# Layout changes between token-major and feature-major moved from TensorE transposes to VectorE block transposes plus SBUF-to-SBUF DMAs (projections, mixer, residual streams, up-projection)

A Trainium2 kernel in Tile, reviewed for correctness before it was run.

## The reference

~~~python
import math
import jax, jax.numpy as jnp
from jax import lax
import numpy as np
D_MODEL = 2048
BATCH = 1
SEQ = 256
DEPTH = 1
N_MEM = 256
DA_HEAD_DIM = 64
DA_WIDTH = D_MODEL // 2
DA_HEADS = DA_WIDTH // (2 * DA_HEAD_DIM)
DA_ROT_DIM = DA_HEAD_DIM // 4
SB_HEAD_DIM = 128
SB_WIDTH = D_MODEL // 2
SB_HEADS = SB_WIDTH // SB_HEAD_DIM
XA_HEADS = 4
XA_HEAD_DIM = 128
XA_WIDTH = XA_HEADS * XA_HEAD_DIM
D_FF = 256 * ((8 * D_MODEL // 3 + 255) // 256)
CONV_WIDTH = 3
ROPE_THETA = 500000.0
Q_BLOCK = 128
EPS = 1e-6
IN_WIDTHS = (DA_WIDTH, DA_WIDTH, DA_WIDTH, SB_WIDTH, SB_WIDTH, SB_WIDTH, D_MODEL, D_MODEL)
N_IN = 3 * DA_WIDTH + 3 * SB_WIDTH + 2 * D_MODEL
kernel_name = "hybrid_diffattn_stickbreaking_gated_block"
def rms_norm(x, g):
    xf = x.astype(jnp.float32)
    y = xf * lax.rsqrt(jnp.mean(xf * xf, axis=-1, keepdims=True) + EPS)
    return (y * g.astype(jnp.float32)).astype(x.dtype)
def rope_tables(seq, rot_dim):
    inv = ROPE_THETA ** (-jnp.arange(0, rot_dim, 2, dtype=jnp.float32) / rot_dim)
    ang = jnp.arange(seq, dtype=jnp.float32)[:, None] * inv[None, :]
    return jnp.cos(ang), jnp.sin(ang)
def partial_rope(x, cos, sin):
    half = cos.shape[-1]
    shape = (1, x.shape[1]) + (1,) * (x.ndim - 3) + (half,)
    c = cos.reshape(shape).astype(x.dtype)
    s = sin.reshape(shape).astype(x.dtype)
    x1, x2, xp = x[..., :half], x[..., half:2 * half], x[..., 2 * half:]
    return jnp.concatenate([x1 * c - x2 * s, x1 * s + x2 * c, xp], axis=-1)
def split_columns(z, widths):
    outs, start = [], 0
    for w in widths:
        outs.append(z[..., start:start + w])
        start += w
    return outs
def differential_attention(q, k, v, lam):
    b, s, h, _, d = q.shape
    nb = s // Q_BLOCK
    scale = d ** -0.5
    qh = q.transpose(0, 2, 3, 1, 4)
    qblk = qh.reshape(b, h, 2, nb, Q_BLOCK, d).transpose(3, 0, 1, 2, 4, 5)
    kh = k.transpose(0, 2, 3, 1, 4)
    vh = v.transpose(0, 2, 1, 3)
    key_pos = jnp.arange(s)
    def block(args):
        qi, i = args
        q_pos = i * Q_BLOCK + jnp.arange(Q_BLOCK)
        sc = jnp.einsum('bhmqd,bhmkd->bhmqk', qi, kh).astype(jnp.float32) * scale
        causal = key_pos[None, :] <= q_pos[:, None]
        p = jax.nn.softmax(jnp.where(causal, sc, -jnp.inf), axis=-1)
        a = p[:, :, 0] - lam * p[:, :, 1]
        return jnp.einsum('bhqk,bhkv->bhqv', a.astype(vh.dtype), vh)
    o = lax.map(block, (qblk, jnp.arange(nb)))
    return o.transpose(1, 0, 3, 2, 4).reshape(b, s, h, 2 * d)
def stick_breaking_attention(q, k, v):
    b, s, h, d = q.shape
    nb = s // Q_BLOCK
    scale = d ** -0.5
    qh = q.transpose(0, 2, 1, 3)
    qblk = qh.reshape(b, h, nb, Q_BLOCK, d).transpose(2, 0, 1, 3, 4)
    kh = k.transpose(0, 2, 1, 3)
    vh = v.transpose(0, 2, 1, 3)
    key_pos = jnp.arange(s)
    def block(args):
        qi, i = args
        q_pos = i * Q_BLOCK + jnp.arange(Q_BLOCK)
        z = jnp.einsum('bhqd,bhkd->bhqk', qi, kh).astype(jnp.float32) * scale
        strict = key_pos[None, :] < q_pos[:, None]
        log_beta = jax.nn.log_sigmoid(z)
        log_1m_beta = jnp.where(strict, jax.nn.log_sigmoid(-z), 0.0)
        tail = lax.cumsum(log_1m_beta, axis=log_1m_beta.ndim - 1, reverse=True) - log_1m_beta
        a = jnp.where(strict, jnp.exp(log_beta + tail), 0.0)
        return jnp.einsum('bhqk,bhkd->bhqd', a.astype(vh.dtype), vh)
    o = lax.map(block, (qblk, jnp.arange(nb)))
    return o.transpose(1, 0, 3, 2, 4).reshape(b, s, h, d)
def parallel_mixer(h, w_in, lambda_q1, lambda_k1, lambda_q2, lambda_k2, da_subln_g,
                   w_proj_a, w_proj_b, w_out, cos, sin, lam_init):
    b, s, _ = h.shape
    z = h @ w_in
    qa, ka, va, qb, kb, vb, ga, gb = split_columns(z, IN_WIDTHS)
    qa = partial_rope(qa.reshape(b, s, DA_HEADS, 2, DA_HEAD_DIM), cos, sin)
    ka = partial_rope(ka.reshape(b, s, DA_HEADS, 2, DA_HEAD_DIM), cos, sin)
    va = va.reshape(b, s, DA_HEADS, 2 * DA_HEAD_DIM)
    lq1, lk1 = lambda_q1.astype(jnp.float32), lambda_k1.astype(jnp.float32)
    lq2, lk2 = lambda_q2.astype(jnp.float32), lambda_k2.astype(jnp.float32)
    lam = jnp.exp(jnp.sum(lq1 * lk1)) - jnp.exp(jnp.sum(lq2 * lk2)) + lam_init
    oa = differential_attention(qa, ka, va, lam)
    oa = (rms_norm(oa, da_subln_g) * (1.0 - lam_init)).reshape(b, s, DA_WIDTH)
    ob = stick_breaking_attention(qb.reshape(b, s, SB_HEADS, SB_HEAD_DIM),
                                  kb.reshape(b, s, SB_HEADS, SB_HEAD_DIM),
                                  vb.reshape(b, s, SB_HEADS, SB_HEAD_DIM)).reshape(b, s, SB_WIDTH)
    merged = jax.nn.sigmoid(ga) * (oa @ w_proj_a) + jax.nn.sigmoid(gb) * (ob @ w_proj_b)
    return merged @ w_out
def memory_cross_attention(h, mem_n, w_xq, w_xkv, w_xo):
    b, s, _ = h.shape
    m = mem_n.shape[1]
    q = (h @ w_xq).reshape(b, s, XA_HEADS, XA_HEAD_DIM)
    kv = mem_n @ w_xkv
    k = kv[..., :XA_WIDTH].reshape(b, m, XA_HEADS, XA_HEAD_DIM)
    v = kv[..., XA_WIDTH:].reshape(b, m, XA_HEADS, XA_HEAD_DIM)
    sc = jnp.einsum('bshd,bmhd->bhsm', q, k).astype(jnp.float32) * (XA_HEAD_DIM ** -0.5)
    p = jax.nn.softmax(sc, axis=-1)
    o = jnp.einsum('bhsm,bmhd->bshd', p.astype(v.dtype), v).reshape(b, s, XA_WIDTH)
    return o @ w_xo
def causal_depthwise_conv(u, w, bias):
    c = u.shape[-1]
    y = lax.conv_general_dilated(u, w[:, None, :].astype(u.dtype), window_strides=(1,),
                                 padding=((CONV_WIDTH - 1, 0),),
                                 dimension_numbers=('NWC', 'WIO', 'NWC'),
                                 feature_group_count=c)
    return y + bias.astype(u.dtype)
def conv_ffn(h, w_up, conv_w, conv_b, w_down):
    u = causal_depthwise_conv(h @ w_up, conv_w, conv_b)
    gate, val = u[..., :D_FF], u[..., D_FF:]
    return (jax.nn.silu(gate) * val) @ w_down
def setup_inputs(seed: int = 0) -> dict:
    key = jax.random.key(seed)
    ks = jax.random.split(key, 24)
    def nrm(k, shape, scale):
        return jax.random.normal(k, shape, dtype=jnp.float32) * scale
    def gain(k, shape):
        return 1.0 + nrm(k, shape, 0.01)
    L, D = DEPTH, D_MODEL
    return {
        "x": nrm(ks[0], (BATCH, SEQ, D), 1.0),
        "mem": nrm(ks[1], (BATCH, N_MEM, D), 1.0),
        "norm_mix_g": gain(ks[2], (L, D)),
        "w_in": nrm(ks[3], (L, D, N_IN), D ** -0.5),
        "lambda_q1": nrm(ks[4], (L, DA_HEAD_DIM), 0.1),
        "lambda_k1": nrm(ks[5], (L, DA_HEAD_DIM), 0.1),
        "lambda_q2": nrm(ks[6], (L, DA_HEAD_DIM), 0.1),
        "lambda_k2": nrm(ks[7], (L, DA_HEAD_DIM), 0.1),
        "da_subln_g": gain(ks[8], (L, 2 * DA_HEAD_DIM)),
        "w_proj_a": nrm(ks[9], (L, DA_WIDTH, D), DA_WIDTH ** -0.5),
        "w_proj_b": nrm(ks[10], (L, SB_WIDTH, D), SB_WIDTH ** -0.5),
        "w_out": nrm(ks[11], (L, D, D), D ** -0.5),
        "norm_x_g": gain(ks[12], (L, D)),
        "norm_mem_g": gain(ks[13], (L, D)),
        "w_xq": nrm(ks[14], (L, D, XA_WIDTH), D ** -0.5),
        "w_xkv": nrm(ks[15], (L, D, 2 * XA_WIDTH), D ** -0.5),
        "w_xo": nrm(ks[16], (L, XA_WIDTH, D), XA_WIDTH ** -0.5),
        "norm_ffn_g": gain(ks[17], (L, D)),
        "w_up": nrm(ks[18], (L, D, 2 * D_FF), D ** -0.5),
        "conv_w": nrm(ks[19], (L, CONV_WIDTH, 2 * D_FF), CONV_WIDTH ** -0.5),
        "conv_b": nrm(ks[20], (L, 2 * D_FF), 0.01),
        "w_down": nrm(ks[21], (L, D_FF, D), D_FF ** -0.5),
        "final_norm_g": gain(ks[22], (D,)),
    }
def reference(x, mem, norm_mix_g, w_in, lambda_q1, lambda_k1, lambda_q2, lambda_k2,
              da_subln_g, w_proj_a, w_proj_b, w_out, norm_x_g, norm_mem_g, w_xq, w_xkv,
              w_xo, norm_ffn_g, w_up, conv_w, conv_b, w_down, final_norm_g):
    cos, sin = rope_tables(x.shape[1], DA_ROT_DIM)
    for l in range(DEPTH):
        lam_init = 0.8 - 0.6 * math.exp(-0.3 * l)
        x = x + parallel_mixer(rms_norm(x, norm_mix_g[l]), w_in[l],
                               lambda_q1[l], lambda_k1[l], lambda_q2[l], lambda_k2[l],
                               da_subln_g[l], w_proj_a[l], w_proj_b[l], w_out[l],
                               cos, sin, lam_init)
        x = x + memory_cross_attention(rms_norm(x, norm_x_g[l]), rms_norm(mem, norm_mem_g[l]),
                                       w_xq[l], w_xkv[l], w_xo[l])
        x = x + conv_ffn(rms_norm(x, norm_ffn_g[l]), w_up[l], conv_w[l], conv_b[l], w_down[l])
    return rms_norm(x, final_norm_g)
_drawn_inputs = setup_inputs
def setup_inputs(seed=0):
    import zlib
    import numpy as np
    out = dict(_drawn_inputs(seed))
    spreads = {}
    factors = {'norm_mix_g': 6.318,
     'lambda_k1': 4.245,
     'lambda_q2': 4.492,
     'da_subln_g': 8.0,
     'norm_x_g': 8.0,
     'norm_mem_g': 8.0,
     'norm_ffn_g': 8.0,
     'conv_b': 8.0,
     'final_norm_g': 5.656}
    for name, (base, spread) in spreads.items():
        noise = np.random.default_rng([zlib.crc32(name.encode()), seed]).standard_normal(out[name].shape)
        drawn = base * np.exp(spread * noise) if base else spread * noise
        out[name] = __import__('jax').numpy.asarray(drawn.astype(out[name].dtype))
    for name, factor in factors.items():
        out[name] = (out[name] * factor).astype(out[name].dtype)
    return out
~~~

## The kernel before

This version passed the check below.

~~~python
import math
from contextlib import ExitStack
import concourse.bass as bass
import concourse.tile as tile
from concourse import mybir
from concourse._compat import with_exitstack
from concourse.masks import make_identity
F32 = mybir.dt.float32
F32R = mybir.dt.float32r
AF = mybir.ActivationFunctionType
ALU = mybir.AluOpType
AX = mybir.AxisListType.X
PSUM = bass.MemoryType.PSUM
P = 128
S = 256
NT = S // P
D = 2048
KD = D // P
FF = 5632
KF = FF // P
U = 512
KB = 4
EPS = 1e-6
NEG = -1e30
LAM_INIT = 0.8 - 0.6 * math.exp(-0.3 * 0)
ROT = 16
HALF = ROT // 2
_PC = {}
_off = 0
for _n, _w in (
    ("g_x", KD), ("g_mem", KD), ("g_ffn", KD),
    ("cw", 3 * 2 * KF), ("cb", 2 * KF), ("g_sub", 1), ("lam", 4 * 64),
    ("rc", NT * ROT), ("rs", NT * ROT),
):
    _PC[_n] = (_off, _off + _w)
    _off += _w
NPC = _off
@with_exitstack
def hybrid_layer(ctx: ExitStack, tc: tile.TileContext, x, xT, mem, memT, gmix, par, gfin,
                 w_in, w_pa, w_pb, w_out, w_xq, w_xkv, w_xo, w_up, w_dn, out):
    nc = tc.nc
    cst = ctx.enter_context(tc.tile_pool(name="cst", bufs=1))
    wr_p = ctx.enter_context(tc.tile_pool(name="wr", bufs=3))
    ws_p = ctx.enter_context(tc.tile_pool(name="ws", bufs=3))
    b4 = ctx.enter_context(tc.tile_pool(name="b4", bufs=34))
    wk = ctx.enter_context(tc.tile_pool(name="wk", bufs=7))
    st = ctx.enter_context(tc.tile_pool(name="st", bufs=4))
    ps_mm = ctx.enter_context(tc.tile_pool(name="ps_mm", bufs=4, space=PSUM))
    ps_sm = ctx.enter_context(tc.tile_pool(name="ps_sm", bufs=4, space=PSUM))
    gm = cst.tile([P, KD], F32, name="gm")
    nc.scalar.dma_start(out=gm, in_=gmix)
    pc = cst.tile([P, NPC], F32, name="pc")
    def col(name, i=None, n=1):
        if name == "g_mix":
            return gm[:, i:i + n]
        a, b = _PC[name]
        return pc[:, a:b] if i is None else pc[:, a + i:a + i + n]
    ident = cst.tile([P, P], F32, name="ident")
    make_identity(nc, ident)
    mhalf = cst.tile([P, 8], F32, name="mhalf")
    nc.gpsimd.memset(mhalf, -0.5)
    ones = cst.tile([P, S], F32, name="ones")
    nc.gpsimd.memset(ones, 1.0)
    mask_le = cst.tile([P, P], F32, name="mask_le")
    mask_lt = cst.tile([P, P], F32, name="mask_lt")
    for m, base in ((mask_le, 0), (mask_lt, -1)):
        nc.gpsimd.memset(m, 0.0)
        nc.gpsimd.affine_select(out=m, in_=m, compare_op=ALU.is_ge, fill=NEG, base=base,
                                pattern=[[-1, P]], channel_multiplier=1)
    clock = [0]
    tasks = []
    def spawn(gen, delay=0):
        tasks.append([clock[0] + delay, gen])
    def tick(most=2):
        clock[0] += 1
        for t in [t for t in tasks if t[0] <= clock[0]][:most]:
            try:
                t[0] = clock[0] + next(t[1])
            except StopIteration:
                tasks.remove(t)
    def drain():
        while tasks:
            tick(len(tasks))
    def act_tile(name):
        return b4.tile([P, 2, 2, S], F32R, tag="b4", name=name)
    def chunk_tile(name, shape):
        return b4.tile(shape, F32, tag="b4", name=name)
    def sm_tile(name):
        return ps_sm.tile([P, U], F32, tag="sm", name=name)
    def split(dst, src, gains=None):
        if gains is None:
            nc.scalar.copy(out=dst[:, 0], in_=src)
            nc.vector.tensor_tensor(out=dst[:, 1], in0=src, in1=dst[:, 0].bitcast(F32),
                                    op=ALU.subtract)
            return
        for j in range(2):
            nc.scalar.activation(out=dst[:, 0, j], in_=src[:, j], func=AF.Copy, scale=gains[j])
            nc.vector.scalar_tensor_tensor(out=dst[:, 1, j], in0=src[:, j], scalar=gains[j],
                                           in1=dst[:, 0, j].bitcast(F32),
                                           op0=ALU.mult, op1=ALU.subtract)
    def transposed(dst, src, n, name, gains=None):
        for h in range(2):
            pt = sm_tile(f"{name}_tp").rearrange("p (j s) -> p j s", j=2)
            for j in range(2):
                for t in range(NT):
                    c = (2 * h + j) * P
                    nc.tensor.transpose(out=pt[:, j, t * P:(t + 1) * P],
                                        in_=src[:, t, c:c + P], identity=ident)
            k0 = 4 * n + 2 * h
            dst[k0 // 2] = act_tile(f"{name}_{h}")
            split(dst[k0 // 2], pt, None if gains is None else [gains(k0), gains(k0 + 1)])
        yield 0
    def sumsq(dst, src):
        junk = wk.tile([P, U], F32, tag="w2", name="junk")
        nc.scalar.activation(out=junk[:, :src.shape[-1]], in_=src, func=AF.Square, accum_out=dst)
    def rstd(ss, n, width, name):
        tot = st.tile([P, n], F32, name=f"{name}_t", tag="st_t")
        nc.vector.tensor_reduce(out=tot, in_=ss, op=ALU.add, axis=AX)
        nc.vector.tensor_scalar(out=tot, in0=tot, scalar1=1.0 / width, scalar2=EPS,
                                op0=ALU.mult, op1=ALU.add)
        r = st.tile([P, n], F32, name=name, tag=name, bufs=1)
        nc.gpsimd.tensor_tensor(out=r, in0=tot, in1=mhalf[:, :n], op=ALU.pow)
        return r
    def scaled(r, c, name):
        o = st.tile([P, NT], F32, name=name, tag=name, bufs=1)
        nc.vector.tensor_scalar(out=o, in0=r, scalar1=c, scalar2=None, op0=ALU.mult)
        return o
    def split_w(src, n, hi_tile, lo_tile):
        hi, lo = hi_tile[:, 0:n, :], lo_tile[:, 0:n, :]
        nc.scalar.copy(out=hi, in_=src)
        nc.vector.tensor_tensor(out=lo, in0=src, in1=hi.bitcast(F32), op=ALU.subtract)
        return hi, lo
    def mm3(out, a, b, start=True, stop=True):
        nc.tensor.matmul(out, lhsT=a[0], rhs=b[0], start=start, stop=False)
        nc.tensor.matmul(out, lhsT=a[0], rhs=b[1], start=False, stop=False)
        nc.tensor.matmul(out, lhsT=a[1], rhs=b[0], start=False, stop=stop)
    def multiply(ps, xs, hi, lo, kt, j, t, last):
        xt = xs[kt // 2]
        mm3(ps, [xt[:, c, kt % 2, t * P:(t + 1) * P] for c in range(2)], (hi[:, j, :], lo[:, j, :]),
            kt == 0, last)
    def product(xs, w, u, kt_n, name, pieces=None, before=None, heap=False):
        ps = [ps_mm.tile([P, U], F32, tag="mm", name=f"{name}_mm{t}") for t in range(NT)]
        k0 = 0
        for n in pieces or [KB] * (kt_n // KB):
            if before:
                before(k0)
            if heap:
                raw = chunk_tile(f"{name}_raw", [P, 2, U])[:, 0:n, :]
            else:
                raw = wr_p.tile([P, KB, U], F32, tag="raw", name=f"{name}_raw")[:, 0:n, :]
            k4 = k0 % KB
            nc.sync.dma_start(out=raw, in_=w[u, k0 // KB].rearrange("p (k c) -> p k c", k=KB)[:, k4:k4 + n])
            for h in range(0, n, 2):
                m = min(2, n - h)
                hi, lo = split_w(raw[:, h:h + m, :], m,
                                 ws_p.tile([P, 2, U], F32R, tag="whi", name=f"{name}_hi"),
                                 ws_p.tile([P, 2, U], F32R, tag="wlo", name=f"{name}_lo"))
                for j in range(m):
                    kt = k0 + h + j
                    for t in range(NT):
                        multiply(ps[t], xs, hi, lo, kt, j, t, kt == kt_n - 1)
                if (k0 + h) % 2 == 0 or m == 1 and kt % 2:
                    tick()
            k0 += n
        return ps
    def load_split(src, gains, i, name):
        r = chunk_tile(f"{name}_raw{i}", [P, 2, S])
        nc.sync.dma_start(out=r, in_=src[:, 2 * i:2 * i + 2, :])
        a = act_tile(f"{name}{i}")
        split(a, r, [col(gains, 2 * i), col(gains, 2 * i + 1)])
        return a
    def input_sumsq(src, ss, n, name):
        c = chunk_tile(f"{name}_c{n}", [P, NT, U])
        nc.sync.dma_start(out=c, in_=src[n])
        for t in range(NT):
            sumsq(ss[:, t, n:n + 1], c[:, t, :])
    nc.scalar.preload_act_table_set("natural_log_exp_and_others")
    def rope(z, t):
        v = z.rearrange("p (m d) -> p m d", d=64)
        a = wk.tile([P, 8, ROT], F32, tag="rope", name="rope_a", bufs=2)
        b = wk.tile([P, 8, ROT], F32, tag="rope", name="rope_b", bufs=2)
        c = col("rc", t * ROT, ROT).unsqueeze(1).broadcast_to([P, 8, ROT])
        s = col("rs", t * ROT, ROT).unsqueeze(1).broadcast_to([P, 8, ROT])
        nc.gpsimd.tensor_tensor(out=a, in0=v[:, :, 0:ROT], in1=c, op=ALU.mult)
        nc.gpsimd.tensor_tensor(out=b[:, :, 0:HALF], in0=v[:, :, HALF:ROT], in1=s[:, :, 0:HALF],
                                op=ALU.mult)
        nc.gpsimd.tensor_tensor(out=b[:, :, HALF:ROT], in0=v[:, :, 0:HALF], in1=s[:, :, HALF:ROT],
                                op=ALU.mult)
        nc.gpsimd.tensor_tensor(out=v[:, :, 0:ROT], in0=a, in1=b, op=ALU.add)
    def proj_T2(ps, r, name):
        dst = [None, None]
        z = chunk_tile(f"{name}_z", [P, NT, U])
        for t in range(NT):
            nc.scalar.activation(out=z[:, t], in_=ps[t], func=AF.Copy, scale=r[:, t:t + 1])
        spawn(transposed(dst, z, 0, name), 2)
        return dst
    def proj_T(ps, r, name, rotate=False):
        dst = chunk_tile(name, [P, 4, S])
        zs = []
        for t in range(NT):
            z = wk.tile([P, U], F32, tag="w2", name=f"{name}_z")
            nc.scalar.activation(out=z, in_=ps[t], func=AF.Copy, scale=r[:, t:t + 1])
            if rotate:
                rope(z, t)
            zs.append(z)
        def rest():
            for t in range(NT):
                pt = sm_tile(f"{name}_tp")
                for h in range(4):
                    nc.tensor.transpose(out=pt[:, h * P:(h + 1) * P],
                                        in_=zs[t][:, h * P:(h + 1) * P], identity=ident)
                nc.vector.tensor_copy(out=dst[:, :, t * P:(t + 1) * P],
                                      in_=pt.rearrange("p (h s) -> p h s", h=4))
            yield 0
        spawn(rest(), 2)
        return dst
    def proj_n(ps, r, name):
        dst = chunk_tile(name, [P, NT, U])
        for t in range(NT):
            nc.scalar.activation(out=dst[:, t, :], in_=ps[t], func=AF.Copy, scale=r[:, t:t + 1])
        return dst
    def attn_T(a, name):
        pt = sm_tile(f"{name}_tp")
        nc.tensor.transpose(out=pt[:, 0:P], in_=a[0][:, 0:P], identity=ident)
        nc.tensor.transpose(out=pt[:, P:2 * P], in_=a[1][:, 0:P], identity=ident)
        nc.tensor.transpose(out=pt[:, 2 * P:3 * P], in_=a[1][:, P:2 * P], identity=ident)
        aT = wk.tile([P, 3 * P], F32, tag="w2", name=f"{name}_aT")
        nc.vector.tensor_copy(out=aT, in_=pt[:, 0:3 * P])
        return aT
    oaT = [None] * 4
    def diff_head(h):
        qT, kT, v, hh = qa[h // 4], ka[h // 4], va[h // 4], h % 4
        at = (slice(0, P), slice(P, 3 * P))
        sc = [sm_tile(f"sa{m}") for m in range(2)]
        nm = st.tile([P, 2, NT], F32, tag="nm", name="nm")
        for m in range(2):
            for i in range(NT):
                nc.tensor.matmul(sc[m][:, at[i]], lhsT=qT[m * 64:(m + 1) * 64, hh, i * P:(i + 1) * P],
                                 rhs=kT[m * 64:(m + 1) * 64, hh, 0:(i + 1) * P], start=True, stop=True)
            dg = sc[m].rearrange("p (i k) -> p i k", i=2)[:, :, 0:P]
            nc.vector.tensor_tensor(out=dg, in0=dg, in1=mask_le.unsqueeze(1).broadcast_to([P, 2, P]),
                                    op=ALU.add)
            for i in range(NT):
                nc.vector.tensor_reduce(out=nm[:, m, i:i + 1], in_=sc[m][:, at[i]], op=ALU.max,
                                        axis=AX, negate=True)
        p = [wk.tile([P, 3 * P], F32, tag="w2", name=f"pa{m}") for m in range(2)]
        sm = st.tile([P, 2, NT], F32, tag="sm", name="sm")
        for m in range(2):
            for i in range(NT):
                nc.scalar.activation(out=p[m][:, at[i]], in_=sc[m][:, at[i]], func=AF.Exp,
                                     bias=nm[:, m, i:i + 1], scale=1.0, accum_out=sm[:, m, i:i + 1])
        nc.vector.reciprocal(out=sm, in_=sm)
        nc.vector.tensor_scalar(out=sm[:, 1], in0=sm[:, 1], scalar1=nlam, scalar2=None, op0=ALU.mult)
        aw = []
        for i in range(NT):
            nc.vector.tensor_scalar(out=p[0][:, at[i]], in0=p[0][:, at[i]], scalar1=sm[:, 0, i:i + 1],
                                    scalar2=None, op0=ALU.mult)
            nc.vector.scalar_tensor_tensor(out=p[0][:, at[i]], in0=p[1][:, at[i]],
                                           scalar=sm[:, 1, i:i + 1], in1=p[0][:, at[i]],
                                           op0=ALU.mult, op1=ALU.add)
            aw.append(p[0][:, at[i]])
        yield 2
        aT = attn_T(aw, "da")
        yield 1
        vc = slice(hh * P, (hh + 1) * P)
        po = sm_tile("oa").rearrange("p (t d) -> p t d", d=P)
        nc.tensor.matmul(po[:, 0], lhsT=aT[:, 0:P], rhs=v[:, 0, vc], start=True, stop=True)
        nc.tensor.matmul(po[:, 1], lhsT=aT[:, P:2 * P], rhs=v[:, 0, vc], start=True, stop=False)
        nc.tensor.matmul(po[:, 1], lhsT=aT[:, 2 * P:3 * P], rhs=v[:, 1, vc], start=False, stop=True)
        ss = st.tile([P, NT, 1], F32, tag="ss_o", name="ss_o")
        for t in range(NT):
            sumsq(ss[:, t], po[:, t])
        tot = st.tile([P, NT], F32, tag="st_o", name="st_o")
        nc.vector.tensor_scalar(out=tot, in0=ss[:, :, 0], scalar1=1.0 / P, scalar2=EPS,
                                op0=ALU.mult, op1=ALU.add)
        ro = st.tile([P, NT], F32, tag="ro", name="ro")
        nc.gpsimd.tensor_tensor(out=ro, in0=tot, in1=mhalf[:, :NT], op=ALU.pow)
        o = wk.tile([P, NT, P], F32, tag="w2", name="o")
        for t in range(NT):
            nc.vector.tensor_scalar(out=o[:, t], in0=po[:, t], scalar1=ro[:, t:t + 1], scalar2=None,
                                    op0=ALU.mult)
        yield 2
        pt = sm_tile("oaT")
        for t in range(NT):
            nc.tensor.transpose(out=pt[:, t * P:(t + 1) * P], in_=o[:, t], identity=ident)
        j = h % 2
        if oaT[h // 2] is None:
            oaT[h // 2] = act_tile(f"oaT{h // 2}")
        dst = oaT[h // 2]
        nc.scalar.activation(out=dst[:, 0, j], in_=pt[:, 0:S], func=AF.Copy, scale=gsub)
        nc.vector.scalar_tensor_tensor(out=dst[:, 1, j], in0=pt[:, 0:S], scalar=gsub,
                                       in1=dst[:, 0, j].bitcast(F32), op0=ALU.mult,
                                       op1=ALU.subtract)
    obT = [None] * 4
    def stick_pair(g):
        aw = [[], []]
        for i in range(NT):
            K = (i + 1) * P
            ps = sm_tile("sb")
            z = ps.rearrange("p (m k) -> p m k", m=2)
            for m in range(2):
                h = 2 * g + m
                nc.tensor.matmul(z[:, m, 0:K], lhsT=qb[h // 4][:, h % 4, i * P:(i + 1) * P],
                                 rhs=kb[h // 4][:, h % 4, 0:K], start=True, stop=True)
            dg = z[:, :, i * P:K]
            nc.vector.tensor_tensor(out=dg, in0=dg, in1=mask_lt.unsqueeze(1).broadcast_to([P, 2, P]),
                                    op=ALU.add)
            l = wk.tile([P, 2, S], F32, tag="w2", name="lb")
            nc.scalar.activation(out=l[:, :, 0:K], in_=z[:, :, 0:K], func=AF.Abs)
            nc.scalar.activation(out=l[:, :, 0:K], in_=l[:, :, 0:K], func=AF.Exp, scale=-1.0)
            nc.scalar.activation(out=l[:, :, 0:K], in_=l[:, :, 0:K], func=AF.Ln, bias=1.0)
            nc.vector.scalar_tensor_tensor(out=l[:, :, 0:K], in0=z[:, :, 0:K], scalar=0.0,
                                           in1=l[:, :, 0:K], op0=ALU.max, op1=ALU.add)
            c = wk.tile([P, 2, S], F32, tag="w2", name="cb")
            for m in range(2):
                nc.vector.tensor_tensor_scan(out=c[:, m, 0:K][:, ::-1], data0=ones[:, 0:K],
                                             data1=l[:, m, 0:K][:, ::-1], initial=0.0,
                                             op0=ALU.mult, op1=ALU.add)
            nc.vector.tensor_tensor(out=c[:, :, 0:K], in0=z[:, :, 0:K], in1=c[:, :, 0:K],
                                    op=ALU.subtract)
            a = wk.tile([P, 2, S], F32, tag="w2", name="ab")
            nc.scalar.activation(out=a[:, :, 0:K], in_=c[:, :, 0:K], func=AF.Exp)
            for m in range(2):
                aw[m].append(a[:, m, :])
        yield 3
        aT = [attn_T(aw[m], "sb") for m in range(2)]
        yield 1
        po = sm_tile("ob").rearrange("p (m s) -> p m s", m=2)
        for m in range(2):
            h = 2 * g + m
            v, vc = vb[h // 4], slice((h % 4) * P, (h % 4 + 1) * P)
            nc.tensor.matmul(po[:, m, 0:P], lhsT=v[:, 0, vc], rhs=aT[m][:, 0:P], start=True, stop=True)
            nc.tensor.matmul(po[:, m, P:S], lhsT=v[:, 0, vc], rhs=aT[m][:, P:2 * P], start=True, stop=False)
            nc.tensor.matmul(po[:, m, P:S], lhsT=v[:, 1, vc], rhs=aT[m][:, 2 * P:3 * P], start=False,
                             stop=True)
        obT[g] = act_tile(f"obT{g}")
        split(obT[g], po)
    hT = []
    def load_h(k0):
        while len(hT) < min(KD, k0 + 2) // 2:
            hT.append(load_split(xT, "g_mix", len(hT), "hT"))
    def unit(u, name, **kw):
        return product(hT, w_in, u, KD, name, **kw)
    def chain(stage, items):
        for i in items:
            yield from stage(i)
            yield 1
    def first(k0):
        load_h(k0)
        if k0 == 6:
            nc.sync.dma_start(out=pc, in_=par)
    r0ss = st.tile([P, NT, 4], F32, name="r0_ss", tag="st_ss")
    pq = unit(0, "qa0", pieces=[1, 1] + [2] * 7, before=first, heap=True)
    lamp = st.tile([P, 2, 64], F32, name="lamp", bufs=1)
    lv = col("lam").rearrange("p (m i d) -> p m i d", m=2, i=2)
    nc.vector.tensor_tensor(out=lamp, in0=lv[:, :, 0, :], in1=lv[:, :, 1, :], op=ALU.mult)
    lams = st.tile([P, 2], F32, name="lams", bufs=1)
    nc.vector.tensor_reduce(out=lams, in_=lamp, op=ALU.add, axis=AX)
    nc.scalar.activation(out=lams, in_=lams, func=AF.Exp)
    nlam = cst.tile([P, 1], F32, name="nlam")
    nc.vector.tensor_tensor(out=nlam, in0=lams[:, 0:1], in1=lams[:, 1:2], op=ALU.subtract)
    nc.vector.tensor_scalar(out=nlam, in0=nlam, scalar1=LAM_INIT, scalar2=-1.0,
                            op0=ALU.add, op1=ALU.mult)
    gsub = cst.tile([P, 1], F32, name="gsub")
    nc.vector.tensor_scalar(out=gsub, in0=col("g_sub"), scalar1=1.0 - LAM_INIT, scalar2=None,
                            op0=ALU.mult)
    pk = unit(2, "ka0", before=lambda k0: input_sumsq(x, r0ss, k0 // KB, "r0"))
    r0 = rstd(r0ss, NT, D, "r0")
    r0a = scaled(r0, 64 ** -0.5, "r0a")
    r0b = scaled(r0, 128 ** -0.5, "r0b")
    qa, ka, va, qb, kb, vb = ([None, None] for _ in range(6))
    for i in range(2):
        qa[i] = proj_T(unit(i, f"qa{i}") if i else pq, r0a, f"qaT{i}", True)
        ka[i] = proj_T(unit(2 + i, f"ka{i}") if i else pk, r0, f"kaT{i}", True)
        va[i] = proj_n(unit(4 + i, f"va{i}"), r0, f"va{i}")
        spawn(chain(diff_head, (4 * i, 4 * i + 2)))
        spawn(chain(diff_head, (4 * i + 1, 4 * i + 3)), 2)
    for i in range(2):
        qb[i] = proj_T(unit(6 + i, f"qb{i}"), r0b, f"qbT{i}")
        kb[i] = proj_T(unit(8 + i, f"kb{i}"), r0, f"kbT{i}")
        vb[i] = proj_n(unit(10 + i, f"vb{i}"), r0, f"vb{i}")
        spawn(chain(stick_pair, (2 * i, 2 * i + 1)))
    gates = [proj_n(unit(u, f"g{u}"), r0, f"gate{u}") for u in range(12, 20)]
    assert not tasks
    mT = [None] * 8
    for n in range(4):
        ga, gb = gates[n], gates[4 + n]
        for g in (ga, gb):
            nc.scalar.activation(out=g, in_=g, func=AF.Sigmoid)
        pa = product(oaT, w_pa, n, 8, f"pa{n}")
        pb = product(obT, w_pb, n, 8, f"pb{n}")
        for t in range(NT):
            nc.vector.tensor_tensor(out=ga[:, t], in0=pa[t], in1=ga[:, t], op=ALU.mult)
            nc.vector.tensor_tensor(out=gb[:, t], in0=pb[t], in1=gb[:, t], op=ALU.mult)
            nc.gpsimd.tensor_tensor(out=ga[:, t], in0=ga[:, t], in1=gb[:, t], op=ALU.add)
        spawn(transposed(mT, ga, n, f"mT{n}"), 2)
    def residual(ps, base, n, ss):
        for t in range(NT):
            nc.vector.tensor_tensor(out=base[:, t], in0=ps[t], in1=base[:, t], op=ALU.add)
            sumsq(ss[:, t, n:n + 1], base[:, t])
    xr = []
    x1T = [None] * 8
    ss1 = st.tile([P, NT, 4], F32, name="ss1", tag="st_ss")
    memTt = []
    rmss = st.tile([P, NT, 4], F32, name="rm_ss", tag="st_ss")
    def load_mem():
        for i in range(KD // 2):
            memTt.append(load_split(memT, "g_mem", i, "memT"))
            yield 2
            if i % 2:
                input_sumsq(mem, rmss, i // 2, "rm")
                yield 2
    for n in range(4):
        xr.append(chunk_tile(f"xr{n}", [P, NT, U]))
        nc.sync.dma_start(out=xr[n], in_=x[n])
        ps = product(mT, w_out, n, KD, f"wo{n}")
        residual(ps, xr[n], n, ss1)
        spawn(transposed(x1T, xr[n], n, f"x1T{n}", lambda k: col("g_x", k)), 2)
        if n == 0:
            spawn(load_mem(), 0)
    r1 = scaled(rstd(ss1, NT, D, "r1"), 128 ** -0.5, "r1x")
    rm = rstd(rmss, NT, D, "rm")
    kx = proj_T2(product(memTt, w_xkv, 0, KD, "kx"), rm, "kxT")
    qx = proj_T2(product(x1T, w_xq, 0, KD, "qx"), r1, "qxT")
    oxT = [act_tile(f"oxT{i}") for i in range(2)]
    pT = [None] * 4
    def cross_weights(h):
        sc = sm_tile("sx").rearrange("p (i k) -> p i k", i=2)
        for i in range(NT):
            mm3(sc[:, i], [qx[h // 2][:, c, h % 2, i * P:(i + 1) * P] for c in range(2)],
                [kx[h // 2][:, c, h % 2] for c in range(2)])
        nm = st.tile([P, 2], F32, tag="nm", name="nm")
        nc.vector.tensor_reduce(out=nm, in_=sc, op=ALU.max, axis=AX, negate=True)
        p = wk.tile([P, 2, S], F32, tag="w2", name="pa")
        sm = st.tile([P, 2], F32, tag="sm", name="sm")
        for i in range(NT):
            nc.scalar.activation(out=p[:, i], in_=sc[:, i], func=AF.Exp, bias=nm[:, i:i + 1],
                                 scale=1.0, accum_out=sm[:, i:i + 1])
        nc.vector.reciprocal(out=sm, in_=sm)
        for i in range(NT):
            nc.vector.tensor_scalar(out=p[:, i], in0=p[:, i], scalar1=sm[:, i:i + 1],
                                    scalar2=None, op0=ALU.mult)
        yield 2
        pt = sm_tile("sxT").rearrange("p (b s) -> p b s", b=2)
        for b in range(2):
            for i in range(NT):
                nc.tensor.transpose(out=pt[:, b, i * P:(i + 1) * P], in_=p[:, i, b * P:(b + 1) * P],
                                    identity=ident)
        pT[h] = wk.tile([P, 2, S], F32, tag="w2", name="pT")
        nc.vector.tensor_copy(out=pT[h], in_=pt)
    for h in range(4):
        spawn(cross_weights(h), 3)
    vx = proj_n(product(memTt, w_xkv, 1, KD, "vx"), rm, "vx")
    drain()
    for g in range(2):
        po = sm_tile("ox").rearrange("p (m s) -> p m s", m=2)
        for m in range(2):
            h = 2 * g + m
            for b in range(2):
                nc.tensor.matmul(po[:, m], lhsT=vx[:, b, h * P:(h + 1) * P], rhs=pT[h][:, b],
                                 start=(b == 0), stop=(b == 1))
        split(oxT[g], po)
    x2T = [None] * 8
    ss2 = st.tile([P, NT, 4], F32, name="ss2", tag="st_ss")
    for n in range(4):
        residual(product(oxT, w_xo, n, 4, f"wxo{n}"), xr[n], n, ss2)
        spawn(transposed(x2T, xr[n], n, f"x2T{n}", lambda k: col("g_ffn", k)), 2)
    r2 = rstd(ss2, NT, D, "r2")
    gT = [None] * (KF // 2)
    def gated(i, z):
        us = []
        for part in range(2):
            pt = sm_tile("uT").rearrange("p (j s) -> p j s", j=2)
            for j in range(2):
                for t in range(NT):
                    c = (2 * part + j) * P
                    nc.tensor.transpose(out=pt[:, j, t * P:(t + 1) * P], in_=z[t][:, c:c + P],
                                        identity=ident)
            u = wk.tile([P, 2, S], F32, tag="w2", name="u")
            for j in range(2):
                f = part * KF + 2 * i + j
                tap = lambda k: col("cw", k * 2 * KF + f)
                nc.scalar.activation(out=u[:, j], in_=pt[:, j], func=AF.Identity, scale=tap(2),
                                     bias=col("cb", f))
                nc.vector.scalar_tensor_tensor(out=u[:, j, 1:], in0=pt[:, j, 0:S - 1], scalar=tap(1),
                                               in1=u[:, j, 1:], op0=ALU.mult, op1=ALU.add)
                nc.vector.scalar_tensor_tensor(out=u[:, j, 2:], in0=pt[:, j, 0:S - 2], scalar=tap(0),
                                               in1=u[:, j, 2:], op0=ALU.mult, op1=ALU.add)
            us.append(u)
        sg = wk.tile([P, 2, S], F32, tag="w2", name="sg")
        nc.scalar.activation(out=sg, in_=us[0], func=AF.Sigmoid)
        nc.vector.tensor_tensor(out=us[0], in0=us[0], in1=us[1], op=ALU.mult)
        nc.vector.tensor_tensor(out=sg, in0=us[0], in1=sg, op=ALU.mult)
        a = act_tile(f"gT{i}")
        split(a, sg)
        gT[i] = a
        yield 0
    for i in range(KF // 2):
        ps = product(x2T, w_up, i, KD, f"up{i}")
        z = [wk.tile([P, U], F32, tag="w2", name=f"zu{t}") for t in range(NT)]
        for t in range(NT):
            nc.scalar.activation(out=z[t], in_=ps[t], func=AF.Copy, scale=r2[:, t:t + 1])
        spawn(gated(i, z), 2)
    ss3 = st.tile([P, NT, 4], F32, name="ss3", tag="st_ss")
    gf = []
    for n in range(3):
        ps = product(gT, w_dn, n, KF, f"dn{n}")
        if n == 0:
            for i in range(2):
                gf.append(chunk_tile(f"gf{i}", [P, 2, U]))
                nc.sync.dma_start(out=gf[i], in_=gfin[i])
        residual(ps, xr[n], n, ss3)
        for t in range(NT):
            nc.gpsimd.tensor_tensor(out=xr[n][:, t], in0=xr[n][:, t], in1=gf[n // 2][:, n % 2], op=ALU.mult)
    part = st.tile([P, NT], F32, name="part", bufs=1)
    nc.vector.tensor_reduce(out=part, in_=ss3[:, :, 0:3], op=ALU.add, axis=AX)
    nc.vector.tensor_scalar(out=part, in0=part, scalar1=1.0 / D, scalar2=EPS, op0=ALU.mult, op1=ALU.add)
    def finish(ps, t):
        y = xr[3][:, t]
        nc.vector.tensor_tensor(out=y, in0=ps, in1=y, op=ALU.add)
        sumsq(ss3[:, t, 3:4], y)
        r = st.tile([P, 1], F32, name=f"r3_{t}", bufs=1)
        nc.vector.tensor_scalar(out=r, in0=ss3[:, t, 3:4], scalar1=1.0 / D, scalar2=part[:, t:t + 1],
                                op0=ALU.mult, op1=ALU.add)
        nc.gpsimd.tensor_tensor(out=r, in0=r, in1=mhalf[:, 0:1], op=ALU.pow)
        for n, eng in ((0, "v"), (1, "s"), (2, "v")):
            o = xr[n][:, t]
            if eng == "v":
                nc.vector.tensor_scalar(out=o, in0=o, scalar1=r, scalar2=None, op0=ALU.mult)
            else:
                nc.scalar.activation(out=o, in_=o, func=AF.Copy, scale=r)
            nc.sync.dma_start(out=out[n, :, t], in_=o)
        nc.vector.scalar_tensor_tensor(out=y, in0=y, scalar=r, in1=gf[1][:, 1], op0=ALU.mult, op1=ALU.mult)
        nc.scalar.dma_start(out=out[3, :, t], in_=y)
    ps = [ps_mm.tile([P, U], F32, tag="mm", name=f"dn3_mm{t}") for t in range(NT)]
    ws, done = [], 0
    for h in range(KF // 2):
        if h % 2 == 0:
            raw = wr_p.tile([P, KB, U], F32, tag="raw", name="dn3_raw")
            nc.sync.dma_start(out=raw, in_=w_dn[3, h // 2].rearrange("p (k c) -> p k c", k=KB))
        ws.append(split_w(raw[:, h % 2 * 2:h % 2 * 2 + 2, :], 2,
                          b4.tile([P, 2, U], F32R, tag="b4", name="dn3_hi"),
                          b4.tile([P, 2, U], F32R, tag="b4", name="dn3_lo")))
        for j in range(2):
            multiply(ps[0], gT, *ws[h], 2 * h + j, j, 0, 2 * h + j == KF - 1)
        last = h == KF // 2 - 1
        if last:
            finish(ps[0], 0)
        upto = h + 1 if last else h + 1 - h // 4
        for d in range(done, upto):
            for j in range(2):
                multiply(ps[1], gT, *ws[d], 2 * d + j, j, 1, 2 * d + j == KF - 1)
        done = max(done, upto)
    finish(ps[1], 1)
def _weight(w, np):
    k, n = w.shape
    w = w.reshape(k // (KB * P), KB, P, n // U, U).transpose(3, 0, 2, 1, 4)
    return np.ascontiguousarray(w).reshape(n // U, k // (KB * P), P, KB * U)
def _tokens(a, np):
    return np.ascontiguousarray(a.reshape(NT, P, D // U, U).transpose(2, 1, 0, 3))
def _features(a, np):
    return np.ascontiguousarray(a.reshape(S, KD, P).transpose(2, 1, 0))
def _rope_tables(np):
    inv = np.float32(500000.0) ** (-np.arange(0, ROT, 2, dtype=np.float32) / np.float32(ROT))
    ang = np.arange(S, dtype=np.float32)[:, None] * inv[None, :].astype(np.float32)
    c, s = np.cos(ang), np.sin(ang)
    c = np.concatenate([c, c], 1).reshape(NT, P, ROT).transpose(1, 0, 2).reshape(P, NT * ROT)
    s = np.concatenate([-s, s], 1).reshape(NT, P, ROT).transpose(1, 0, 2).reshape(P, NT * ROT)
    return c.astype(np.float32), s.astype(np.float32)
def kernel(**inputs):
    import numpy as np
    import concourse.bacc as bacc
    from concourse.bass_utils import run_bass_kernel_spmd
    a = {k: np.asarray(v) for k, v in inputs.items()}
    cols = lambda v: v.reshape(-1, P).T
    rc, rs = _rope_tables(np)
    lam = np.concatenate([a[k].reshape(-1) for k in ("lambda_q1", "lambda_k1", "lambda_q2", "lambda_k2")])
    par = np.ascontiguousarray(np.concatenate([
        cols(a["norm_x_g"][0]), cols(a["norm_mem_g"][0]),
        cols(a["norm_ffn_g"][0]), cols(a["conv_w"][0].reshape(-1)), cols(a["conv_b"][0]),
        cols(a["da_subln_g"][0]), np.broadcast_to(lam, (P, 256)), rc, rs], axis=1))
    up = a["w_up"][0].reshape(D, 2, FF // S, S).transpose(0, 2, 1, 3).reshape(D, 2 * FF)
    gfin = np.ascontiguousarray(np.broadcast_to(a["final_norm_g"].reshape(2, 1, 2, U), (2, P, 2, U)))
    arrays = {
        "x": _tokens(a["x"][0], np), "xT": _features(a["x"][0], np),
        "mem": _tokens(a["mem"][0], np), "memT": _features(a["mem"][0], np),
        "gmix": np.ascontiguousarray(cols(a["norm_mix_g"][0])), "par": par, "gfin": gfin,
        "w_in": _weight(a["w_in"][0], np), "w_pa": _weight(a["w_proj_a"][0], np),
        "w_pb": _weight(a["w_proj_b"][0], np), "w_out": _weight(a["w_out"][0], np),
        "w_xq": _weight(a["w_xq"][0], np), "w_xkv": _weight(a["w_xkv"][0], np),
        "w_xo": _weight(a["w_xo"][0], np), "w_up": _weight(up, np),
        "w_dn": _weight(a["w_down"][0], np),
    }
    nc = bacc.Bacc("TRN2", target_bir_lowering=False, num_devices=1)
    args, feed = [], {}
    for name, v in arrays.items():
        feed[f"in_{name}"] = v
        args.append(nc.dram_tensor(f"in_{name}", v.shape, mybir.dt.from_np(v.dtype),
                                   kind="ExternalInput").ap())
    args.append(nc.dram_tensor("out_0", (D // U, P, NT, U), F32, kind="ExternalOutput").ap())
    with tile.TileContext(nc, schedule_with_timeline_sim=True) as tc, tc.manual_schedule(engines={mybir.EngineType.SP}):
        hybrid_layer(tc, *args)
    r = run_bass_kernel_spmd(nc, [feed], core_ids=[0])
    got = np.asarray(r.results[0]["out_0"])
    return np.ascontiguousarray(got.transpose(2, 1, 0, 3)).reshape(1, S, D)
~~~

## The change

The change takes most 128×128 transposes off TensorE and out of the small PSUM pool. `turn` transposes 32×32 blocks on VectorE into a `blk` tile, and `regroup` moves the sixteen block positions to their final partitions with DMAs on the sync queue. The tasks are split into steps with `yield`, so that each DMA leg overlaps the weight products. The up-projection is scaled in place in PSUM and turned straight from there, which also frees `wk` tiles.

~~~diff
--- before.py
+++ after.py
@@ -97,8 +97,19 @@
             nc.scalar.activation(out=dst[:, 0, j], in_=src[:, j], func=AF.Copy, scale=gains[j])
             nc.vector.scalar_tensor_tensor(out=dst[:, 1, j], in0=src[:, j], scalar=gains[j],
                                            in1=dst[:, 0, j].bitcast(F32),
                                            op0=ALU.mult, op1=ALU.subtract)
+    def turn(blk, src, t):
+        nc.vector.transpose(out=blk[:, :, t * P:(t + 1) * P], in_=src.rearrange("p (f c) -> p f c", c=P))
+    def regroup(dst, blk):
+        q = P // 4
+        d, s = (v.rearrange("p f (t c) -> p (f t) c", t=NT) for v in (dst, blk))
+        for a in range(4):
+            for b in range(4):
+                nc.sync.dma_start(out=d[b * q:(b + 1) * q, :, a * q:(a + 1) * q],
+                                  in_=s[a * q:(a + 1) * q, :, b * q:(b + 1) * q])
+    def flip_tile(name):
+        return chunk_tile(f"{name}_blk", [P, U // P, S])
     def transposed(dst, src, n, name, gains=None):
         for h in range(2):
             pt = sm_tile(f"{name}_tp").rearrange("p (j s) -> p j s", j=2)
             for j in range(2):
@@ -108,8 +119,21 @@
                                         in_=src[:, t, c:c + P], identity=ident)
             k0 = 4 * n + 2 * h
             dst[k0 // 2] = act_tile(f"{name}_{h}")
             split(dst[k0 // 2], pt, None if gains is None else [gains(k0), gains(k0 + 1)])
+        yield 0
+    def flipped(dst, src, n, name, gains=None):
+        blk = flip_tile(name)
+        for t in range(NT):
+            turn(blk, src[:, t], t)
+        yield 2
+        z = chunk_tile(f"{name}_z", [P, U // P, S])
+        regroup(z, blk)
+        yield 2
+        for h in range(2):
+            k0 = 4 * n + 2 * h
+            dst[k0 // 2] = act_tile(f"{name}_{h}")
+            split(dst[k0 // 2], z[:, 2 * h:2 * h + 2], None if gains is None else [gains(k0), gains(k0 + 1)])
         yield 0
     def sumsq(dst, src):
         junk = wk.tile([P, U], F32, tag="w2", name="junk")
         nc.scalar.activation(out=junk[:, :src.shape[-1]], in_=src, func=AF.Square, accum_out=dst)
@@ -203,17 +227,14 @@
             if rotate:
                 rope(z, t)
             zs.append(z)
         def rest():
+            blk = flip_tile(name)
             for t in range(NT):
-                pt = sm_tile(f"{name}_tp")
-                for h in range(4):
-                    nc.tensor.transpose(out=pt[:, h * P:(h + 1) * P],
-                                        in_=zs[t][:, h * P:(h + 1) * P], identity=ident)
-                nc.vector.tensor_copy(out=dst[:, :, t * P:(t + 1) * P],
-                                      in_=pt.rearrange("p (h s) -> p h s", h=4))
-            yield 0
-        spawn(rest(), 2)
+                turn(blk, zs[t], t)
+            yield 3
+            regroup(dst, blk)
+        spawn(rest(), 1)
         return dst
     def proj_n(ps, r, name):
         dst = chunk_tile(name, [P, NT, U])
         for t in range(NT):
@@ -392,9 +413,9 @@
         for t in range(NT):
             nc.vector.tensor_tensor(out=ga[:, t], in0=pa[t], in1=ga[:, t], op=ALU.mult)
             nc.vector.tensor_tensor(out=gb[:, t], in0=pb[t], in1=gb[:, t], op=ALU.mult)
             nc.gpsimd.tensor_tensor(out=ga[:, t], in0=ga[:, t], in1=gb[:, t], op=ALU.add)
-        spawn(transposed(mT, ga, n, f"mT{n}"), 2)
+        spawn(flipped(mT, ga, n, f"mT{n}"), 0)
     def residual(ps, base, n, ss):
         for t in range(NT):
             nc.vector.tensor_tensor(out=base[:, t], in0=ps[t], in1=base[:, t], op=ALU.add)
             sumsq(ss[:, t, n:n + 1], base[:, t])
@@ -414,9 +435,9 @@
         xr.append(chunk_tile(f"xr{n}", [P, NT, U]))
         nc.sync.dma_start(out=xr[n], in_=x[n])
         ps = product(mT, w_out, n, KD, f"wo{n}")
         residual(ps, xr[n], n, ss1)
-        spawn(transposed(x1T, xr[n], n, f"x1T{n}", lambda k: col("g_x", k)), 2)
+        spawn(flipped(x1T, xr[n], n, f"x1T{n}", lambda k: col("g_x", k)), 0)
         if n == 0:
             spawn(load_mem(), 0)
     r1 = scaled(rstd(ss1, NT, D, "r1"), 128 ** -0.5, "r1x")
     rm = rstd(rmss, NT, D, "rm")
@@ -463,29 +484,27 @@
     x2T = [None] * 8
     ss2 = st.tile([P, NT, 4], F32, name="ss2", tag="st_ss")
     for n in range(4):
         residual(product(oxT, w_xo, n, 4, f"wxo{n}"), xr[n], n, ss2)
-        spawn(transposed(x2T, xr[n], n, f"x2T{n}", lambda k: col("g_ffn", k)), 2)
+        spawn(flipped(x2T, xr[n], n, f"x2T{n}", lambda k: col("g_ffn", k)), 0)
     r2 = rstd(ss2, NT, D, "r2")
     gT = [None] * (KF // 2)
-    def gated(i, z):
+    def gated(i, blk):
+        uT = chunk_tile("uT", [P, U // P, S])
+        regroup(uT, blk)
+        yield 3
         us = []
         for part in range(2):
-            pt = sm_tile("uT").rearrange("p (j s) -> p j s", j=2)
-            for j in range(2):
-                for t in range(NT):
-                    c = (2 * part + j) * P
-                    nc.tensor.transpose(out=pt[:, j, t * P:(t + 1) * P], in_=z[t][:, c:c + P],
-                                        identity=ident)
             u = wk.tile([P, 2, S], F32, tag="w2", name="u")
             for j in range(2):
                 f = part * KF + 2 * i + j
+                z = uT[:, 2 * part + j]
                 tap = lambda k: col("cw", k * 2 * KF + f)
-                nc.scalar.activation(out=u[:, j], in_=pt[:, j], func=AF.Identity, scale=tap(2),
+                nc.scalar.activation(out=u[:, j], in_=z, func=AF.Identity, scale=tap(2),
                                      bias=col("cb", f))
-                nc.vector.scalar_tensor_tensor(out=u[:, j, 1:], in0=pt[:, j, 0:S - 1], scalar=tap(1),
+                nc.vector.scalar_tensor_tensor(out=u[:, j, 1:], in0=z[:, 0:S - 1], scalar=tap(1),
                                                in1=u[:, j, 1:], op0=ALU.mult, op1=ALU.add)
-                nc.vector.scalar_tensor_tensor(out=u[:, j, 2:], in0=pt[:, j, 0:S - 2], scalar=tap(0),
+                nc.vector.scalar_tensor_tensor(out=u[:, j, 2:], in0=z[:, 0:S - 2], scalar=tap(0),
                                                in1=u[:, j, 2:], op0=ALU.mult, op1=ALU.add)
             us.append(u)
         sg = wk.tile([P, 2, S], F32, tag="w2", name="sg")
         nc.scalar.activation(out=sg, in_=us[0], func=AF.Sigmoid)
@@ -496,12 +515,13 @@
         gT[i] = a
         yield 0
     for i in range(KF // 2):
         ps = product(x2T, w_up, i, KD, f"up{i}")
-        z = [wk.tile([P, U], F32, tag="w2", name=f"zu{t}") for t in range(NT)]
-        for t in range(NT):
-            nc.scalar.activation(out=z[t], in_=ps[t], func=AF.Copy, scale=r2[:, t:t + 1])
-        spawn(gated(i, z), 2)
+        blk = flip_tile(f"up{i}")
+        for t in range(NT):
+            nc.scalar.activation(out=ps[t], in_=ps[t], func=AF.Copy, scale=r2[:, t:t + 1])
+            turn(blk, ps[t], t)
+        spawn(gated(i, blk), 5)
     ss3 = st.tile([P, NT, 4], F32, name="ss3", tag="st_ss")
     gf = []
     for n in range(3):
         ps = product(gT, w_dn, n, KF, f"dn{n}")
~~~

## The check

The check is the build for the chip, then a run in the instruction-level simulator with its race detector on. The run must end, and the outputs must be finite and agree with the reference within bounds. The ways it can end:

A. it passes
B. a data race: two accesses to the same memory (SBUF, PSUM or DRAM) that nothing orders, a PSUM bank conflict among them
C. a semaphore race: a wait that different increments can meet, or an increment or clear that is not ordered with a wait and can change what the wait sees
D. deadlock or hang: instructions wait on each other for ever, whether the build finds the cycle, the simulator stops, or the run times out
E. NaN or inf turns up in an output or on the way
F. wrong values: finite, but they differ from the reference by more than the check allows
G. a read of memory that was never written or still holds another tile's data, or an access out of bounds
H. the build refuses the kernel: no space, an operand or instruction that the hardware rules do not allow, or a check of the builder such as low-precision accumulation
I. the chip stops the program with an error

## The review, before the run

**Index map.** The Trainium skill (VectorE: DVE Perf Modes) says the Vector transpose turns each 32×32 block independently. So `turn` gives blk[32a+i, f, 128t+32b+j] = src_t[32a+j, 128f+32b+i]. `regroup` copies `s[a*q:(a+1)*q, :, b*q:(b+1)*q]` to `d[b*q:(b+1)*q, :, a*q:(a+1)*q]`. The result is d[32b+i, f, 128t+32a+j] = src_t[32a+j, 128f+32b+i], the full transpose. The view `p (f t) c` merges cleanly, with steps 256 and 128 and t of 2. The sixteen (a, b) pairs cover every byte of `dst` once. Both `t` halves of `blk` are written before any DMA reads it.

**Trace order against readers.** A dependency exists only if the writer is traced first, so ticks matter.
- `rest`: steps at +1 and +4. The next product gives 8 ticks and heads are spawned after it. Around ticks 33 and 36 only one head chain is due beside `rest`, so the limit of two delays nothing.
- `mT`, n=3: spawned at 192, steps at 193, 195 and 197. `mT[6]` exists after kt 9 and is needed at kt 12.
- `x1T`, n=3: finishes inside `kx`. `load_mem` appends its eighth tile at tick 221 and its last sum of squares at 223, before `rm`.
- `x2T` is tightest, since each `w_xo` product has two ticks and three tasks come due at c+7. The tasks finish at c+7, c+9, c+12 and c+13. `up0` first uses their tiles after c+8, c+10, c+12 and c+14. The third meets its deadline exactly: the tick after kt 7 assigns `x2T[4]`, which kt 8 reads.
- `gated(i)`: steps at +5 and +8, so `gT[20]` lands on the last tick of `up21` and `gT[21]` early in `dn0`. `assert not tasks` holds, because the last stick chain ends about tick 107 of 160.

**b4 slots (34).** Gates phase: 8 hT + 4 oaT + 4 obT + 8 gates = 24. During `wo3` the peak is about 23. The dangerous stretch is `up20`: xr 4 + x2T 8 + gT 19 + blk + uT = 33. When `gT[19]` is first written, `blk` and `uT` have had their last read, giving 32; then `blk` for 20 makes 33. In `up21` the same sum would be 34 even if no x2T tile were released, and five are by then. The down phase starts with 4 + 22 + 2 gf = 28, as before.

**SP order.** SP keeps program order. Each regroup waits on turns and a product whose weight loads were issued earlier, and for a free destination slot that depends on work earlier in the code, so no cycle forms.

**Buffers in flight.** `xr` and `ga` are turned before any later overwrite is traced. `blk` cannot be recycled before its DMAs complete, because release depends on all accessors. The start of the kernel already queues many loads on the sync queue, so bursts on the DMA semaphores are not new.

**PSUM.** `nc.scalar.activation(out=ps[t], in_=ps[t], ...)` writes fp32, and `turn(blk, ps[t], t)` reads the same tile, so the two are ordered. The next user of the bank starts with `start=True`. `wk` pressure falls, since `zs` dies one tick earlier and `zu` is gone.

**DMA legality.** Source and destination are F32, so nothing casts; the Trainium skill (DMA: Bandwidth & Descriptors) reserves casts for the GpSimd queue. Each access pattern steps partitions in dim 0 only, with 128-byte runs and 256 descriptors.

**Numerics.** The new path only moves data. Gains, `r2`, convolution taps and the feature index `2 * part + j` match the old layout.

**Least trust.** `nc.vector.transpose` on fp32, with a three-dimensional strided output and, in the up phase, a PSUM source. The arithmetic assumes the free dims are streamed flat in groups of 32; 128 columns per row fit that. A builder restriction there would be a refusal, and another meaning would give wrong values.

Chances: A 0.74, B 0.03, C 0.02, D 0.05, E 0.01, F 0.04, G 0.02, H 0.08, I 0.01.

Forecast: A

## The result

The version passed the check. It also gave the right result on a Trainium2 chip.

## Which parts matter

Each of these was run through the same check:

- the change without its part at lines 207 to 396 (from `for t in range(NT):`) of the kernel before: passed the check

## Why

The check passed and the chip gave the right result, so the new path moves every element to its place. The reasons below come from the code. No run isolates them one by one.

**Index map.** As the review says, the Vector transpose turns 32×32 blocks only, so `turn` leaves the block grid where it was. `regroup` finishes the job:

- `d[b * q:(b + 1) * q, :, a * q:(a + 1) * q]` takes `s[a * q:(a + 1) * q, :, b * q:(b + 1) * q]`, so block (a, b) lands at (b, a).
- The sixteen pairs write each byte of the destination once.
- Both `turn` calls of a `blk` come before its `regroup` in the code.

With a and b in the same places on both sides the blocks would stay in the old grid, and the values would be finite but wrong (not run).

**Trace order.** Tile can order a reader only after a writer that the code has already issued, so tick counts decide this. The tightest place is `x2T`. Let c be the clock before the first `w_xo` product; each of those products gives two ticks.

- The tasks are spawned at c+2, c+4, c+6 and c+8.
- At c+7 three are due and `most=2` holds the third back to c+8. It then regroups at c+10 and splits at c+12.
- `up0` starts at c+8 and gives one tick per two k tiles. The tick after kt 7 is c+12, and kt 8 is the first to use `x2T[4]`.

One tick later, `xt = xs[kt // 2]` would be None and the build would stop in Python (not run). The margin in `mT` is wider: `mT[6]` exists after kt 9 of the first `w_out` product and kt 12 needs it.

`proj_T` leaves no None to stop on, because `dst` exists before `regroup(dst, blk)` fills it. A head traced too early would read bytes with no earlier writer (not run). The regroup for `ka[i]` is traced four ticks into the `va` product. The heads are spawned only after that product's eight ticks.

**Slots.** `blk`, `z` and `uT` share the 34 slots of tag `b4`. Near the end of the up phase the count is 4 `xr`, 8 `x2T` and 20 `gT`, plus the next `blk`, which makes 33. A slot goes to a tile at its first write. `gT[i]` is first written after `uT` has been read and its `blk` has been copied, so those two are not added.

**SP order.** `manual_schedule` keeps SP in code order. Each `regroup` waits for turns, and for a free destination slot, that depend on work earlier in the code. No SP instruction waits on a later one.

**PSUM.** In the up phase ScalarE writes `ps[t]` in place in fp32 and `turn(blk, ps[t], t)` reads the same tile, so Tile orders the two. Each `ps` tile fills a whole bank, so work on `ps[0]` and `ps[1]` uses different banks.

**The run with a part left out.** Without lines 207 to 396, `proj_T` and `mT` keep their TensorE transposes while `x1T`, `x2T` and the up phase use the new path. That run also passed, so the other uses do not depend on that part. The reverse split is not run.

The runs do not test how much slack the ticks or slots have, nor show whether the kernel became faster.

## On a chip

The simulator pass leaves open how real DMAs and VectorE behave with 128-byte runs, where the Trainium skill ("DMA: Bandwidth & Descriptors") says a transfer below 512 B becomes a read-modify-write, and neighbouring runs of one row come from different DMAs. The reported chip run gave the right result, which answers this for that run; nothing shown says how many runs there were or how fast it was.

## The review in hindsight

The forecast of A was right. The step that decided it was writing out the index map, "The result is d[32b+i, f, 128t+32a+j] = src_t[32a+j, 128f+32b+i], the full transpose", together with the tick count for `x2T`: "The third meets its deadline exactly". That count included the limit of two tasks per tick, without which the delay at c+7 would not show.

The slot count of 33 against 34 was done at the right place. The suspicion about `nc.vector.transpose` with a strided fp32 output and a PSUM source was left open, and no line of the kernel could close it; the run did.

One small flaw is that the absolute clock values are low by one. "The next product gives 8 ticks" holds for the later `w_in` products, but `qa0` is called with `pieces=[1, 1] + [2] * 7`. Its first two pieces each tick, so it gives 9 ticks. The gates therefore end at 161, and ticks 33 and 36 are really 34 and 37. Every later time and deadline shifts together, so no conclusion changes.

## What to carry to other kernels

When a one-step transpose becomes a VectorE block transpose plus DMAs, write the element map with all indices, since the Vector transpose leaves the 32×32 block grid in place. When work is split into delayed steps, count the step that creates or fills each buffer against its first reader, including any limit on steps per tick. Then count the slots of the shared tag at the moment each tile is first written, since the extra staging tiles come out of the same pool.
